# A change to a kernel

A Trainium2 kernel in raw Bass. Each change is traced through the code before it is run; then its result is given, and at the end why.

## The inputs

From the reference program:

~~~python
D_MODEL = 1024
BATCH = 1
SEQ = 256
DEPTH = 2
CHUNK = 64
N_MIXERS = 2
D_FF = 2816
PLE_DIM = 256
S5_GROUP = 16
S5_GROUPS = D_MODEL // S5_GROUP
S5_STATE = 64
SB_HEAD_DIM = 64
SB_HEADS = D_MODEL // SB_HEAD_DIM
Q_BLOCK = 128
N_A = (DEPTH + 1) // 2
N_B = DEPTH // 2
EPS = 1e-6
DT_MIN = 1e-3
DT_MAX = 1e-1
kernel_name = 'hybrid_s5_stickbreaking_macaron'
_drawn_inputs = setup_inputs
def setup_inputs(seed: int = 0) -> dict:
    key = jax.random.key(seed)
    ks = jax.random.split(key, 32)
    f32 = jnp.float32
    nrm = lambda k, shape, s: jax.random.normal(k, shape, f32) * s
    gain = lambda k, shape: 1.0 + 0.02 * jax.random.normal(k, shape, f32)
    d_in = D_MODEL ** -0.5
    a_im0 = math.pi * jnp.arange(S5_STATE, dtype=f32)
    return {
        'x': jax.random.normal(ks[0], (BATCH, SEQ, D_MODEL), f32),
        'p': jax.random.normal(ks[1], (DEPTH, BATCH, SEQ, PLE_DIM), f32),
        'ffn1_norm': gain(ks[2], (DEPTH, D_MODEL)),
        'ffn1_w1': nrm(ks[3], (DEPTH, D_MODEL, D_FF), d_in),
        'ffn1_w3': nrm(ks[4], (DEPTH, D_MODEL, D_FF), d_in),
        'ffn1_w2': nrm(ks[5], (DEPTH, D_FF, D_MODEL), D_FF ** -0.5),
        'mix_norm': gain(ks[6], (DEPTH, D_MODEL)),
        'ffn2_norm': gain(ks[7], (DEPTH, D_MODEL)),
        'ffn2_w1': nrm(ks[8], (DEPTH, D_MODEL, D_FF), d_in),
        'ffn2_w3': nrm(ks[9], (DEPTH, D_MODEL, D_FF), d_in),
        'ffn2_w2': nrm(ks[10], (DEPTH, D_FF, D_MODEL), D_FF ** -0.5),
        'ple_norm': gain(ks[11], (DEPTH, D_MODEL)),
        'ple_proj': nrm(ks[12], (DEPTH, PLE_DIM, D_MODEL), PLE_DIM ** -0.5),
        'ple_gate': nrm(ks[13], (DEPTH, D_MODEL, D_MODEL), d_in),
        's5_w_in': nrm(ks[14], (N_A, D_MODEL, D_MODEL), d_in),
        's5_a_re': -0.5 + 0.01 * jax.random.normal(ks[15], (N_A, S5_GROUPS, S5_STATE), f32),
        's5_a_im': a_im0 + 0.01 * jax.random.normal(ks[16], (N_A, S5_GROUPS, S5_STATE), f32),
        's5_log_dt': jax.random.uniform(ks[17], (N_A, S5_GROUPS), f32,
                                        math.log(DT_MIN), math.log(DT_MAX)),
        's5_b_re': nrm(ks[18], (N_A, S5_GROUPS, S5_STATE, S5_GROUP), (2 * S5_GROUP) ** -0.5),
        's5_b_im': nrm(ks[19], (N_A, S5_GROUPS, S5_STATE, S5_GROUP), (2 * S5_GROUP) ** -0.5),
        's5_c_re': nrm(ks[20], (N_A, S5_GROUPS, S5_GROUP, S5_STATE), S5_STATE ** -0.5),
        's5_c_im': nrm(ks[21], (N_A, S5_GROUPS, S5_GROUP, S5_STATE), S5_STATE ** -0.5),
        's5_d': jax.random.normal(ks[22], (N_A, D_MODEL), f32),
        's5_w_glu': nrm(ks[23], (N_A, D_MODEL, 2 * D_MODEL), d_in),
        'sb_w_qkv': nrm(ks[24], (N_B, D_MODEL, 3 * D_MODEL), d_in),
        'sb_w_o': nrm(ks[25], (N_B, D_MODEL, D_MODEL), d_in),
        'final_norm': gain(ks[26], (D_MODEL,)),
    }
def setup_inputs(seed=0):
    import zlib
    import numpy as np
    out = dict(_drawn_inputs(seed))
    spreads = {}
    factors = {'ffn1_norm': 5.244,
     'mix_norm': 12.838,
     'ffn2_norm': 6.251,
     'ple_norm': 64.0,
     's5_a_re': 64.0,
     's5_b_re': 3.119,
     's5_b_im': 3.188,
     's5_c_re': 3.149,
     's5_c_im': 3.158,
     'final_norm': 7.837}
    for name, (base, spread) in spreads.items():
        noise = np.random.default_rng([zlib.crc32(name.encode()), seed]).standard_normal(out[name].shape)
        drawn = base * np.exp(spread * noise) if base else spread * noise
        out[name] = __import__('jax').numpy.asarray(drawn.astype(out[name].dtype))
    for name, factor in factors.items():
        out[name] = (out[name] * factor).astype(out[name].dtype)
    return out
~~~

## The kernel

This version passes the check below. Parts that the changes do not touch are left out, as marked.

~~~python
from contextlib import ExitStack
import concourse.bass as bass
from concourse import mybir
F32 = mybir.dt.float32
F32R = mybir.dt.float32r
BF16 = mybir.dt.bfloat16
ALU = mybir.AluOpType
ACT = mybir.ActivationFunctionType
P = 128
EPS = 1e-6
HALF = [0, 0, 1, 0, 1, 0, 1, 0, 1, 0]
TURN = 6.28125, 0.0019354820251464844, -1.7484556e-07
ROUND = 12582912.0
class Stage:
    def __init__(self, kind, layer, index, first_chunk, operand, ffn, gates, ples):
        self.kind, self.layer = kind, layer
# ... lines 17 to 26 left out
def plan(kinds):
    stages, n, u, f, e, q = [], 0, 0, 0, 0, 0
    for index, (kind, layer) in enumerate(kinds):
# ... lines 30 to 35 left out
def hybrid_trunk(nc, x, p, ffn1_norm, ffn1_w1, ffn1_w3, ffn1_w2, mix_norm, ffn2_norm, ffn2_w1, ffn2_w3, ffn2_w2,
                 ple_norm, ple_proj, ple_gate, s5_w_in, s5_a_re, s5_a_im, s5_log_dt, s5_b_re, s5_b_im,
                 s5_c_re, s5_c_im, s5_d, s5_w_glu, sb_w_qkv, sb_w_o, final_norm, out, kinds=KINDS):
    _, T, D = x.shape
    DFF = ffn1_w1.shape[2]
    KD = D // P
    TB = T // P
    NG = DFF // 256
    NB = KD // 2
    RING = 3
    stages, n_chunks = plan(kinds)
# ... lines 47 to 49 left out
    H, S = s5_b_re.shape[3], s5_b_re.shape[2]
    NQ = D // (2 * H)
    TAU, NC = 4, T // 4
# ... lines 53 to 58 left out
    with ExitStack() as ctx:
# ... lines 60 to 70 left out
        def sem(name):
            return ctx.enter_context(nc.semaphore(name))
# ... lines 73 to 75 left out
        xT = sb("xT", [P, KD, T])
# ... lines 77 to 85 left out
        gain_rows = sb("gain_rows", [9 * KD, P])
        gain = sb("gain", [P, 9 * KD])
# ... lines 88 to 103 left out
        ident = sb("ident", [P, P])
# ... lines 105 to 110 left out
        w_state_out = sb("w_state_out", [P, 2, NQ, TAU + 1, 2, H])
# ... lines 112 to 122 left out
        tmp = sb("tmp", [P, 2, NQ * 32], at=spot["decay"])
        small = sb("small", [P, 32, NQ], at=spot["p_hi"])
# ... lines 125 to 136 left out
        pairs = [ctx.enter_context(nc.psum_tensor(f"acc{b}", [P, 2, 2, T], F32)) for b in range(NB // 2)]
        acc = [pairs[b // 2][:, b % 2] for b in range(NB)]
        bank = [ctx.enter_context(nc.psum_tensor(f"bank{b}", [P, 2, T], F32)) for b in range(2)]
        stat = ctx.enter_context(nc.psum_tensor("stat", [P, 512], F32))
        misc = ctx.enter_context(nc.psum_tensor("misc", [P, 512], F32))
# ... lines 142 to 148 stand in the diff
        p_landed = sem("p_landed")
        p_turned = sem("p_turned")
# ... lines 151 to 154 left out
        s5_turned, small_ready = sem("s5_turned"), sem("small_ready")
        c_landed, b_landed = sem("c_landed"), sem("b_landed")
        c_turned, c_ready = sem("c_turned"), sem("c_ready")
        angle_ready, lam_squared, inverse_ready = sem("angle_ready"), sem("lam_squared"), sem("inverse_ready")
        phasors_ready = sem("phasors_ready")
        pool_step = sem("pool_step")
        weights_ready = sem("weights_ready")
        dense_ready, halves_placed = sem("dense_ready"), sem("halves_placed")
        state_zeroed, state_first = sem("state_zeroed"), sem("state_first")
# ... lines 164 to 179 left out
        gain_turned = sem("gain_turned")
        gain_ready = sem("gain_ready")
        acc_done = sem("acc_done")
        x_new = sem("x_new")
# ... lines 184 to 228 left out
        def x_bank(g):
            return [acc[1].rearrange("p a t -> p (a t)"), acc[2].rearrange("p a t -> p (a t)")] if g == NB - 1 else \
                [acc[3].rearrange("p a t -> p (a t)"), misc[:, :]]
        y_bank = [stat, acc[0].rearrange("p a t -> p (a t)"), stat, misc]
        def c_half(b, i, e):
            t = acc[b].rearrange("p a t -> p (a t)").rearrange("p (q e h) -> p q e h", e=2, h=H)
            return c_in[S * e:S * e + S, i, 16 * b:16 * b + 16, :], t[S * i:S * i + S, :, e, :]
# ... lines 236 to 242 stand in the diff
        def block_rows(b, c):
            return within[b].rearrange("p (i c) x -> p i c x", c=4)[:, :, c, :]
# ... lines 245 to 249 left out
        out_bank = [bank[0], bank[1], stat.rearrange("p (k t) -> p k t", k=2), misc.rearrange("p (k t) -> p k t", k=2)]
        ple_bank = [acc[2], acc[0], acc[1], acc[2]]
        proj_bank = [bank[0], bank[1], misc.rearrange("p (k t) -> p k t", k=2), acc[3]]
        val_bank = [[t.rearrange("p a t -> p (a t)") for t in pair] for pair in ((bank[0], bank[1]), (acc[2], acc[3]))]
# ... lines 254 to 258 left out
        def _(sp):
# ... lines 260 to 273 left out
            def load_b(i):
                src = (s5_b_re, s5_b_im)[i][0].rearrange("(q e) p h -> (e p) q h", e=2)
                sp.dma_start(b_in[:, i], src).then_inc(b_landed, 16)
# ... lines 277 to 365 left out
        def _(pool):
            pool.memset(ident[:, :], 0.0).then_inc(ident_zeroed, 1)
# ... lines 368 to 374 left out
            def norm(v):
# ... lines 376 to 380 left out
                pool.tensor_tensor(square_sum[:, :, :], squares[:, 0], squares[:, 1], ALU.add).then_inc(sq, 2)
                for b in range(2, last):
                    pool.wait_ge(sq, 4 * v + b)
                    pool.wait_ge(squared, 4 * v + b + 1)
                    pool.tensor_tensor(square_sum[:, :, :], square_sum[:, :, :], squares[:, b % 2], ALU.add)\
                        .then_inc(sq, 1)
                pool.wait_ge(sq, 4 * v + last)
# ... lines 388 to 397 stand in the diff
            pool.memset(ident_b[:, :], 0.0).then_inc(masks_made, 1)
            pool.memset(masked_b[:, :], 0.0).then_inc(masks_made, 1)
# ... lines 400 to 414 left out
            def link(ins):
                links[0] += 1
                ins.then_inc(pool_step, 1)
                pool.wait_ge(pool_step, links[0])
            def tt(o, a, b, op=ALU.mult):
                link(pool.tensor_tensor(o, a, b, op))
            def ts(o, a, m, b):
# ... lines 422 to 442 stand in the diff
                    link(pool.tensor_tensor(skip[r], ident[r, r].unsqueeze(1).broadcast_to([32, KD, 32]),
                                            small[r, 3, 0:KD].unsqueeze(2).broadcast_to([32, KD, 32]), ALU.mult))
# ... lines 445 to 454 stand in the diff
                    tt(o_re, x, y, ALU.subtract)
                    tt(x, a_re, b_im)
                    tt(y, a_im, b_re)
                    tt(o_im, x, y, ALU.add)
# ... lines 459 to 467 stand in the diff
                tt(sm(t0), sm(decay_log), sm(lam_re))
                tt(sm(t1), a_im[1], sm(lam_im))
                tt(sm(fr), sm(t0), sm(t1), ALU.add)
# ... lines 471 to 483 stand in the diff
                def dense_table(i, p_re, p_im, values, signs):
                    p_re, p_im = over(p_re, H), over(p_im, H)
                    for part, op in enumerate(signs):
                        tt(xy[0], p_re, values[:, part])
                        tt(xy[1], p_im, values[:, 1 - part])
                        if part == 0 and i >= 2:
                            pool.wait_ge(halves_placed, 2 * i - 2)
# ... lines 491 to 501 stand in the diff
                pool.memset(within[1][:, :, :], 0.0).then_inc(weights_ready, 1)
                pool.wait_ge(halves_placed, 2 * 2 * TAU)
                for _ in range(2):
                    tt(sm(mag), sm(mag), sm(mag))
                e_re, e_im = sm(E), sm(E + 1)
                product(e_re, e_im, sm(cos), sm(sin), sm(cos), sm(sin), sm(t0), sm(t1))
                product(sm(fr), sm(fi), e_re, e_im, e_re, e_im, sm(t0), sm(t1))
                link(pool.memset(turn_cos[:, :, 0:1], 1.0))
                link(pool.memset(turn_sin[:, :, 0:1], 0.0))
                n, cur, new = 1, (sm(fr), sm(fi)), (e_re, e_im)
                def doubled():
                    xn = [tmp[:, i, 0:NQ * n].rearrange("p (q c) -> p q c", c=n) for i in range(2)]
                    product(turn_cos[:, :, n:2 * n], turn_sin[:, :, n:2 * n], turn_cos[:, :, 0:n], turn_sin[:, :, 0:n],
                            over(cur[0], n), over(cur[1], n), *xn)
                while n < NC:
                    doubled()
                    if 2 * n < NC:
                        product(*new, *cur, *cur, sm(t0), sm(t1))
                    cur, new, n = new, cur, 2 * n
# ... lines 521 to 527 stand in the diff
                    s5_parameters()
                if st.kind == "attn":
                    attention()
        @block.scalar
# ... lines 532 to 538 stand in the diff
                act.wait_ge(raw_landed[slot], uses * 16)
                if not isinstance(n, int) or n >= RING:
                    act.wait_ge(pe_done, n - (RING - 1))
                act.activation(w_hi[:, slot, 0:width], raw[:, slot, 0:width], ACT.Copy).then_inc(hi_done, 1)
# ... lines 543 to 545 left out
            def high_parts(v, u, b):
                act.wait_ge(x_new, 4 * v + b + 1)
                for k in (2 * b, 2 * b + 1):
                    act.activation(op_hi[:, HALF[u], k, :], xT[:, k, :], ACT.Copy,
                                   scale=gain_col(stages[v], k)).then_inc(op_hi_done, 1)
            def square(v, b):
                act.wait_ge(x_new, 4 * v + b + 1)
                if b >= 2 or v > 0:
                    act.wait_ge(squares_used, 4 * v + 2 * (b >= 2))
                act.activation(squares[:, b % 2], xT[:, 2 * b:2 * b + 2, :], ACT.Square).then_inc(squared, 1)
# ... lines 556 to 560 left out
            def ffn(st, nxt):
# ... lines 562 to 567 left out
                def do_g_hi(g, half):
                    act.wait_ge(prod_done, base + g + 1)
                    act.activation(g_hi[:, half], prod[:, :, :], ACT.Copy).then_inc(g_hi_done, 1)
                split(n0 + 3)
# ... lines 572 to 577 stand in the diff
                def part(n, j, g):
                    m = n0 + j - 2
                    if nxt.kind == "s5" and isinstance(n, int):
                        take_turned(n + j - 3 - n0)
                    split_hi(n + j, m % RING, g * 2 + (m // RING + 1))
                    if nxt.kind == "s5" and isinstance(n, int):
# ... lines 584 to 591 stand in the diff
                            zero_state(1)
                        if (g, j) == (4, 2):
                            first_state()
# ... lines 595 to 620 left out
            def ffn_in_two(st, nxt):
                n0, base = st.n0, NG * st.f
                def copy_low(h, n):
                    act.wait_ge(pe_done, n)
                    act.activation(low_part[:, h], pairs[h][:, :, 1, :], ACT.Copy).then_inc(low_copied, 1)
                for g in range(NG):
# ... lines 627 to 642 left out
                    act.activation(g_all[:, 2 * g:2 * g + 2, 0, :], prod[:, :, :], ACT.Copy).then_inc(g_hi_done, 1)
# ... lines 644 to 672 left out
            def s5_in():
                act.wait_ge(s5_landed, 16 * 4)
                act.activation(s5_rows[:, 2, :].rearrange("q (e p) -> q e p", e=2),
                               dt_rows[:, :].unsqueeze(2).broadcast_to([NQ, 2, S]), ACT.Copy).then_inc(rows_spread, 1)
            def s5_take():
                act.wait_ge(s5_turned, 1)
                act.activation(small[:, 2, :], misc[:, P + NQ * 2:P + NQ * 3], ACT.Exp).then_inc(small_ready, 1)
                act.activation(small[:, 0:2, :].rearrange("p i q -> p (i q)"), misc[:, P:P + 2 * NQ], ACT.Copy)\
                    .then_inc(small_ready, 1)
                act.activation(small[:, 3, 0:KD], misc[:, P + NQ * 3:P + NQ * 3 + KD], ACT.Copy).then_inc(small_ready, 1)
            def c_take(b):
# ... lines 684 to 688 left out
                ins.then_inc(c_ready, 1)
            def zero_state(i):
                half = w_state_out[:, 1, 16 * i:16 * i + 16].rearrange("p q t e h -> p (q t e h)")
                act.activation(half.rearrange("p (n c) -> p n c", c=P), zeros_b[:, :].unsqueeze(1).broadcast_to([P, 20, P]),
                               ACT.Copy).then_inc(state_zeroed, 1)
            def first_state():
                act.wait_ge(state_zeroed, 4)
                act.wait_ge(c_ready, 2)
                for e in range(2):
                    r = slice(64 * e, 64 * e + 64)
                    for part in range(2):
                        act.activation(w_state_out[r, part, :, 0, e, :], c_in[r, part], ACT.Copy).then_inc(state_first, 1)
            def place_halves(i):
                act.wait_ge(dense_ready, 2 * i + 2)
                for e in range(2):
                    r = slice(64 * e, 64 * e + 64)
                    o = w_in_state[r, :, :, i, e, :] if i < TAU else w_state_out[r, :, :, i - TAU + 1, e, :]
                    act.activation(o, dense[r, i % 2].rearrange("p i (q h) -> p i q h", h=H), ACT.Copy).then_inc(halves_placed, 1)
            def s5_phasors():
                act.wait_ge(angle_ready, 1)
                act.activation(small[:, 6, :], small[:, 4, :], ACT.Exp).then_inc(phasors_ready, 1)
                act.activation(small[:, 8, :], small[:, 5, :], ACT.Sin).then_inc(phasors_ready, 1)
                act.activation(small[:, 7, :], small[:, 5, :], ACT.Abs).then_inc(rows_spread, 1)
                act.wait_ge(rows_spread, 2)
                act.activation(small[:, 7, :], small[:, 7, :], ACT.Sin, scale=-1.0, bias=half_pi[:, 0:1])\
                    .then_inc(phasors_ready, 1)
            def s5_blocks(c):
# ... lines 716 to 721 left out
                for quad in (2, 3):
                    r = slice(32 * quad, 32 * quad + 32)
                    act.activation(o[r, :, 32 * quad:P], o[0:32, :, 0:P - 32 * quad], ACT.Copy).then_inc(block_taken, 1)
            def take_turned(c):
# ... lines 726 to 730 left out
                act.activation(w_in_state[:, s % 2, 4 * i:4 * i + 4].rearrange("p q t e h -> p (q t e h)"), stat[:, :],
                               ACT.Copy).then_inc(turned_taken, 1)
            def s5(st, nxt):
                n0, zu = st.n0, st.u + 1
                def place(j):
                    act.wait_ge(u_turned, j + 1)
                    act.activation(u_steps[:, 8 * j:8 * j + 8, :].rearrange("p q c -> p (q c)"),
                                   bank[j % 2].rearrange("p a t -> p (a t)"), ACT.Copy).then_inc(u_placed, 1)
# ... lines 739 to 766 left out
            def attention(st, nxt):
# ... lines 768 to 781 left out
                def rounded_drop(h):
# ... lines 783 to 785 left out
                    act.activation(drop_both[:, h % DEPTH, 0], drop[:, h % DEPTH], ACT.Copy).then_inc(drop_hi_done, 1)
# ... lines 787 to 800 left out
                for s in range(STEPS):
# ... lines 802 to 808 left out
                    else:
# ... lines 810 to 815 left out
                        if s >= 3:
                            j = (s - 3) // 2
                            act.wait_ge(o_done, 2 * j + 2)
                            act.activation(op_hi[:, HALF[o_set], j, :], o_bank, ACT.Copy).then_inc(op_hi_done, 1)
                for j in range(NB):
                    split(n0 + 31 + j)
                    prep(nxt.v, nxt.u, [j])
# ... lines 823 to 834 stand in the diff
            if any(o.kind == "s5" for o in stages):
                s5_in()
# ... lines 837 to 839 left out
            for st, nxt in zip(stages, stages[1:] + [None]):
                if st.kind[:3] == "ffn":
                    (ffn_in_two if st.v else ffn)(st, nxt)
                if st.kind == "s5":
                    s5(st, nxt)
# ... lines 845 to 856 left out
        def _(dve):
            def split_lo(n, slot, width=1024):
                dve.wait_ge(hi_done, n + 1)
                dve.tensor_tensor(w_lo[:, slot, 0:width], raw[:, slot, 0:width], w_hi[:, slot, 0:width].bitcast(F32),
                                  ALU.subtract).then_inc(lo_done, 1)
# ... lines 862 to 873 left out
            def stat_mean(v):
                dve.wait_ge(sum_col, v + 1)
                dve.tensor_scalar(mean_sq[:, :], stat[:, 0:TB], 1.0 / D, EPS, ALU.mult, ALU.add).then_inc(mean_ready, 1)
# ... lines 877 to 884 left out
            def residual_from_acc(v, u, f, n):
                dve.wait_ge(x_new, 4 * v)
                for b in range(NB):
                    dve.wait_ge(acc_done, NB * f + b + 1)
                    dve.scalar_tensor_tensor(out=xT[:, 2 * b:2 * b + 2, :], in0=acc[b][:, :, :], scalar=0.5,
                                             in1=xT[:, 2 * b:2 * b + 2, :], op0=ALU.mult, op1=ALU.add)\
                                                 .then_inc(x_new, 1)
# ... lines 892 to 897 left out
            def link(ins, wait=True):
                links[0] += 1
# ... lines 900 to 908 stand in the diff
                def take_a(n, g):
                    dve.wait_ge(pe_done, n + 1)
                    if st.f or not isinstance(g, int) or g:
                        dve.wait_ge(silu_done, base + g)
                    dve.tensor_tensor(a_n[:, :, :], bank[0][:, :, :], r_bc, ALU.mult).then_inc(a_taken, 1)
                def take_b(n, g):
                    dve.wait_ge(pe_done, n + 1)
                    dve.tensor_tensor(b_n[:, :, :], bank[1][:, :, :], r_bc, ALU.mult).then_inc(b_taken, 1)
# ... lines 917 to 920 left out
                    dve.tensor_tensor(prod[:, :, :], silu[:, :, :], b_n[:, :, :], ALU.mult).then_inc(prod_done, 1)
                def do_g_lo(g, half):
                    dve.wait_ge(g_hi_done, base + g + 1)
# ... lines 924 to 939 stand in the diff
                        s5_blocks(n + j - 3 - n0)
                def group(g):
# ... lines 942 to 964 left out
            def ffn_in_two(st, nxt):
# ... lines 966 to 968 left out
                def sum_a(g):
# ... lines 970 to 972 left out
                    dve.tensor_tensor(a_n[:, :, :], pairs[0][:, :, 0, :], low_part[:, 0], ALU.add).then_inc(a_taken, 1)
                def norm_a(g):
                    dve.wait_ge(a_taken, base + g + 1)
                    dve.tensor_tensor(a_n[:, :, :], a_n[:, :, :], r_bc, ALU.mult).then_inc(a_normed, 1)
                def take_b(g):
                    dve.wait_ge(pe_done, n0 + 4 * g + 4)
                    dve.wait_ge(low_copied, copied + 2 * g + 2)
                    dve.tensor_tensor(b_n[:, :, :], pairs[1][:, :, 0, :], low_part[:, 1], ALU.add).then_inc(b_taken, 1)
# ... lines 981 to 983 left out
                    dve.tensor_tensor(prod[:, :, :], silu[:, :, :], b_n[:, :, :], ALU.mult).then_inc(prod_done, 1)
                def low_g(g):
                    dve.wait_ge(g_hi_done, base + g + 1)
                    dve.tensor_tensor(g_all[:, 2 * g:2 * g + 2, 1, :], prod[:, :, :], g_all[:, 2 * g:2 * g + 2, 0, :].bitcast(F32),
                                      ALU.subtract).then_inc(g_lo_done, 1)
                def residual(j):
# ... lines 990 to 992 left out
                    dve.tensor_tensor(b_n[:, :, :], y[:, :, 0, :], low_part[:, j % 2], ALU.add).then_inc(down_summed, 1)
# ... lines 994 to 997 left out
                    dve.wait_ge(x_new, 4 * nxt.v)
                    dve.tensor_tensor(xj, xj, b_n[:, :, :], ALU.add).then_inc(x_new, 1)
# ... lines 1000 to 1030 left out
            def p_low(q):
                dve.wait_ge(p_hi_done, q + 1)
                dve.tensor_tensor(p_lo[:, :, :], misc[:, :].rearrange("p (k t) -> p k t", k=2), p_hi[:, :, :].bitcast(F32),
                                  ALU.subtract).then_inc(p_lo_done, 1)
            def ple(st, nxt):
# ... lines 1036 to 1044 left out
                for j in range(NB):
# ... lines 1046 to 1048 left out
                    dve.tensor_tensor(a_n[:, :, :], ple_bank[j][:, :, :], r_bc, ALU.mult).then_inc(gate_taken, 1)
# ... lines 1050 to 1052 left out
                    dve.tensor_tensor(b_n[:, :, :], proj_bank[j][:, :, :], silu[:, :, :], ALU.mult).then_inc(gated, 1)
# ... lines 1054 to 1083 left out
            def s5(st, nxt):
# ... lines 1085 to 1091 left out
                A, B, C, E = (t.rearrange("p a t -> p (a t)") for t in (a_n, b_n, silu, prod))
# ... lines 1093 to 1105 left out
                def turn_back(g):
# ... lines 1107 to 1113 left out
                    link(dve.tensor_tensor(A, x_re, cos, ALU.mult), wait=False)
                    link(dve.tensor_tensor(B, x_im, sin, ALU.mult), wait=False)
                    link(dve.tensor_tensor(C, x_im, cos, ALU.mult), wait=False)
                    link(dve.tensor_tensor(E, x_re, sin, ALU.mult))
                    link(dve.tensor_tensor(A, A, B, ALU.add), wait=False)
                    dve.tensor_tensor(C, C, E, ALU.subtract).then_inc(x_back, 1)
                def scan(g):
                    cos, sin, fall = tables(g)
                    dve.wait_ge(dve_step, links[0])
                    dve.tensor_tensor_scan(B, fall, A, 0.0, ALU.mult, ALU.add).then_inc(scanned, 1)
                    dve.wait_ge(x_back, g + 1)
                    dve.tensor_tensor_scan(E, fall, C, 0.0, ALU.mult, ALU.add).then_inc(scanned, 1)
                    dve.wait_ge(scanned, 2 * g + 2)
                    link(dve.tensor_tensor(A, B, cos, ALU.mult), wait=False)
# ... lines 1128 to 1130 left out
                    dve.tensor_tensor(s_re, A, C, ALU.subtract).then_inc(state_re, 1)
                    dve.wait_ge(state_re, g + 1)
                    link(dve.tensor_tensor(A, B, sin, ALU.mult), wait=False)
                    link(dve.tensor_tensor(C, E, cos, ALU.mult))
                    dve.tensor_tensor(s_im, A, C, ALU.add).then_inc(state_im, 1)
                for i in range(24):
# ... lines 1137 to 1141 left out
                    if i >= 8:
                        which, j, half = GLU[i - 8]
                        if half and which == OUT:
# ... lines 1145 to 1149 left out
                            dve.tensor_tensor(b_n[:, :, :], y[:, :, :], silu[:, :, :], ALU.mult).then_inc(gated, 1)
                            dve.wait_ge(gated, st.e + j + 1)
                            dve.wait_ge(x_new, 4 * v)
                            xj = xT[:, 2 * j:2 * j + 2, :]
                            dve.tensor_tensor(xj, xj, b_n[:, :, :], ALU.add).then_inc(x_new, 1)
                split(n0 + 26)
                op_low(v, u, NB - 1)
            def attention(st, nxt):
# ... lines 1158 to 1167 left out
                def take_out(j):
                    xj = xT[:, 2 * j:2 * j + 2, :]
                    dve.wait_ge(x_new, 4 * nxt.v)
                    dve.tensor_tensor(xj, xj, out_bank[j][:, :, :], ALU.add).then_inc(x_new, 1)
# ... lines 1172 to 1185 left out
                def low_drop(h):
                    dve.wait_ge(drop_hi_done, h + 1)
                    dve.tensor_tensor(drop_both[:, h % DEPTH, 1], drop[:, h % DEPTH],
                                      drop_both[:, h % DEPTH, 0].bitcast(F32), ALU.subtract).then_inc(drop_lo_done, 1)
                def drop_of(h):
# ... lines 1191 to 1193 left out
                    dve.scalar_tensor_tensor(out=drop[:, h % DEPTH], in0=z_bank[h % Z_BANKS][:, 0:HW], scalar=0.0,
                                             in1=z_log[:, h % DEPTH], op0=ALU.max, op1=ALU.add).then_inc(drop_done, 1)
                for s in range(STEPS):
# ... lines 1197 to 1204 left out
                    else:
# ... lines 1206 to 1209 left out
                        if s >= 3:
                            j = (s - 3) // 2
                            dve.wait_ge(op_hi_done, KD * o_set + j + 1)
                            dve.tensor_tensor(op_lo[:, HALF[o_set], j, :], o_bank, op_hi[:, HALF[o_set], j, :].bitcast(F32),
                                              ALU.subtract).then_inc(op_lo_done, 1)
                for j in range(NB):
                    dve.wait_ge(pe_done, n0 + 29 + j)
# ... lines 1217 to 1228 stand in the diff
            op_low(0, 0, 3)
            split(2)
            for st, nxt in zip(stages, stages[1:] + [None]):
                if st.kind[:3] == "ffn":
                    (ffn_in_two if st.v else ffn)(st, nxt)
                if st.kind == "s5":
                    s5(st, nxt)
# ... lines 1236 to 1239 left out
                if st.kind == "final":
                    stat_mean(st.v)
                    dve.wait_ge(r_ready, st.v + 1)
                    for tb in range(TB):
                        for j in range(NB // 2):
                            dve.wait_ge(out_turned, j + 1)
                            dve.tensor_scalar(rows_in[:, tb, 256 * j:256 * j + 256], acc[j][:, tb, :], r_col[:, tb:tb + 1],
                                              None, ALU.mult).then_inc(out_rows[0], 1)
        @block.tensor
        def _(pe):
# ... lines 1250 to 1294 left out
            def ple(st):
                n0, u = st.n0, st.u
                pe.wait_ge(p_lo_done, st.q + 1)
                for early in (True, False):
                    for kt in range(2):
                        if early:
                            pe.wait_ge(lo_done, n0 + kt + 1)
                        else:
                            pe.wait_ge(x_new, 4 * st.v + 4)
# ... lines 1304 to 1314 left out
            def s5_turn():
# ... lines 1316 to 1319 left out
                pe.transpose(misc[:, P + NQ * 3:P + NQ * 3 + KD], s5_rows[0:KD, 3, :], ident[0:KD, 0:KD]).then_inc(s5_turned, 1)
# ... lines 1321 to 1353 left out
            def s5(st):
# ... lines 1355 to 1441 left out
            def exponent(h):
                zb = z_bank[h % Z_BANKS]
                pe.wait_ge(drop_lo_done, h + 1)
                def add(o, a, b):
# ... lines 1446 to 1541 left out
            def wide(h, m, wh, wl, x, first, last):
# ... lines 1543 to 1545 left out
            def ffn_in_two(st, nxt):
# ... lines 1547 to 1561 left out
                pe.wait_ge(x_new, 4 * v + 2)
                for g in range(NG):
# ... lines 1564 to 1568 left out
                    if g == 0:
                        pe.wait_ge(x_new, 4 * v + 4)
# ... lines 1571 to 1581 left out
                for j in range(NB):
# ... lines 1583 to 1587 left out
                    for c in range(6):
# ... lines 1589 to 1591 left out
                        for kk in kks:
# ... lines 1593 to 1595 left out
                            for m in range(2):
                                cols = slice((kk * 2 + m) * P, (kk * 2 + m + 1) * P)
                                mm = wide(h, m, w_hi[:, n % RING, cols], w_lo[:, n % RING, cols], g_all[:, f], f == 0,
                                          f == 2 * NG - 1)
# ... lines 1600 to 1606 stand in the diff
                                          p_rows[:, tb, kt * P:(kt + 1) * P], ident[:, :])
                mm.then_inc(p_turned, 1)
            def ffn(st, nxt):
# ... lines 1610 to 1627 left out
                if st.v:
                    pe.wait_ge(x_new, 4 * v)
# ... lines 1630 to 1632 left out
                    pe.wait_ge(gate_ready, st.e - 3)
                up(n0, n0, 0, ready=False, hooks={7: s5_turn} if nxt.kind == "s5" else {})
# ... lines 1635 to 1641 stand in the diff
                                              p_rows[:, tb, kt * P:(kt + 1) * P], ident[:, :])
                    mm.then_inc(p_turned, 1)
# ... lines 1644 to 1650 left out
                def whole(g, first=False):
# ... lines 1652 to 1656 left out
                    if first:
                        pe.wait_ge(c_ready, 2)
# ... lines 1659 to 1672 left out
                    if m % 2:
                        mm.then_inc(acc_done, 1)
# ... lines 1675 to 1689 stand in the diff
                    (ffn_in_two if st.v else ffn)(st, nxt)
                if st.kind == "s5":
                    s5(st)
# ... lines 1693 to 1729 left out
~~~

## The check

Each version is built for the chip and then run in the instruction-level simulator with its race detector on. The run must end, and the outputs must be finite and agree with the reference within bounds. A version can fail by a data race, a semaphore race, a deadlock, NaN or inf, wrong values, a read of memory that it has not written, or a refusal by the build. The simulator fills memory that was never written with NaN and refuses most reads of bytes that still belong to an earlier tile. The race detector takes semaphore waits and drains, with what follows from them, as order. Queue order serves between TensorE's matmuls and transposes, except in the row-tile case below; on another engine it does not order a compute instruction's write after an earlier compute instruction's read, whatever the distance. It also counts as data races, when nothing orders them, two engines on one PSUM bank and 32-partition quadrant, reads included; two matmuls from different row tiles of one tiling mode into one bank and quadrant; and two Pool instructions in which different Q7 cores both read or both write the same 16 partitions, the cores being counted from each operand's start partition. A wait on an engine's compute instruction covers its earlier compute instructions. Most reads of SBUF or PSUM bytes last written under another tensor's name are refused, padding included.

## Change 1, to the kernel above

~~~diff
--- before.py
+++ after.py
@@ -142,7 +142,7 @@
         raw_landed = [sem(f"raw_landed{s}") for s in range(RING)]
         hi_done, lo_done, pe_done = sem("hi_done"), sem("lo_done"), sem("pe_done")
         rows_landed = sem("rows_landed")
-        gains_landed = sem("gains_landed")
+        first_gain_landed, gains_landed = sem("first_gain_landed"), sem("gains_landed")
         consts_ready = sem("consts_ready")
         ident_zeroed = sem("ident_zeroed")
         x_turned = sem("x_turned")
@@ -236,7 +236,7 @@
         z_set = [o.u + 1 for o in stages if o.kind == "s5"]
         def peeled(nxt):
             return 3 if nxt.kind == "s5" else 1
-        HALVES_AT = [(3, 3), (3, 6), (4, 4), (5, 2), (5, 5), (6, 4), (7, 2), (7, 6)]
+        HALVES_AT = [(2, 5), (3, 2), (3, 6), (4, 4), (5, 2), (5, 6), (6, 4), (7, 2)]
         def block_at(c):
             i = c - (CHUNKS["ffn1"] - 4 - NQ // 2 + 1)
             return i if 0 <= i < NQ // 2 else None
@@ -388,10 +388,6 @@
                 pool.tensor_tensor(square_sum[:, 0], square_sum[:, 0], square_sum[:, 1], ALU.add).then_inc(sum_ready, 1)
                 pool.wait_ge(mean_ready, v + 1)
                 pool.tensor_tensor(r_col[:, :], mean_sq[:, :], minus_half[:, :], ALU.pow).then_inc(r_ready, 1)
-                if v == 0 and any(o.kind == "s5" for o in stages):
-                    s5_angles()
-                    s5_skip()
-                    pool.memset(w_state_out[:, 0, NQ // 2:], 0.0).then_inc(state_zeroed, 1)
             pool.wait_ge(consts_ready, 5)
             pool.memset(minus_tri[:, :].bitcast(F32), -1.0).then_inc(masks_made, 1)
             pool.memset(minus_ones[:, :].bitcast(F32), -1.0).then_inc(masks_made, 1)
@@ -422,21 +418,6 @@
                 link(pool.tensor_scalar(o, a, m, b, ALU.mult, ALU.add))
             def sm(i):
                 return small[:, i, :]
-            def s5_angles():
-                lam_re, lam_im, dt, decay_log, angle, t0, t1, t2 = (sm(i) for i in (0, 1, 2, 4, 5, 11, 12, 13))
-                pool.wait_ge(small_ready, 3)
-                link(pool.tensor_scalar(lam_re, lam_re, -1e-4, None, ALU.min))
-                tt(t1, lam_re, lam_re)
-                tt(t2, lam_im, lam_im)
-                pool.tensor_tensor(t2, t1, t2, ALU.add).then_inc(lam_squared, 1)
-                tt(angle, lam_im, dt)
-                tt(decay_log, lam_re, dt)
-                ts(t0, angle, 1.0 / (2 * 3.141592653589793), ROUND)
-                link(pool.tensor_scalar(t0, t0, -ROUND, None, ALU.add))
-                for part in TURN:
-                    link(pool.tensor_scalar(t1, t0, -part, None, ALU.mult))
-                    tt(angle, angle, t1, ALU.add)
-                pool.tensor_scalar(angle, angle, 3.1415925, -3.1415925, ALU.min, ALU.max).then_inc(angle_ready, 1)
             def s5_skip():
                 for quad in range(4):
                     r = slice(32 * quad, 32 * quad + 32)
@@ -445,10 +426,7 @@
             def s5_parameters():
                 lam_re, lam_im, dt, skip_col, decay_log, angle, mag, cos, sin, fr, fi, t0, t1, t2 = range(14)
                 A, F, E = 14, 22, 0
-                pool.wait_ge(inverse_ready, 1)
                 pool.wait_ge(phasors_ready, 3)
-                pool.wait_ge(b_landed, 16 * 2)
-                pool.wait_ge(c_ready, 2)
                 def product(o_re, o_im, a_re, a_im, b_re, b_im, x, y):
                     tt(x, a_re, b_re)
                     tt(y, a_im, b_im)
@@ -459,9 +437,20 @@
                 a_re = [None] + [sm(A + j) for j in range(4)]
                 a_im = [None] + [sm(A + 4 + j) for j in range(4)]
                 f_re, f_im = [sm(F + j) for j in range(4)], [sm(F + 4 + j) for j in range(4)]
-                wide = [tmp[:, i, 0:3 * NQ].rearrange("p (j q) -> p j q", j=3) for i in range(2)]
-                def alike(x, n):
-                    return x.unsqueeze(1).broadcast_to([P, n, NQ])
+                a_all = small[:, A:A + 8, :].rearrange("p (i j) q -> p i j q", i=2)
+                f_all = small[:, F:F + 8, :].rearrange("p (i j) q -> p i j q", i=2)
+                def complex_product(o, a, b_re, b_im, xy):
+                    x, y = xy
+                    tt(x, a, b_re)
+                    tt(y, a, b_im)
+                    tt(o[:, 0], x[:, 0], y[:, 1], ALU.subtract)
+                    tt(o[:, 1], x[:, 1], y[:, 0], ALU.add)
+                def scratch_of(n):
+                    xy = [tmp[:, i, 0:2 * n * NQ].rearrange("p (i j q) -> p i j q", i=2, j=n) for i in range(2)]
+                    return xy if n > 1 else [t[:, :, 0, :] for t in xy]
+                def alike(x, n=1):
+                    return x.unsqueeze(1).broadcast_to([P, 2, NQ]) if n == 1 else \
+                        x.unsqueeze(1).unsqueeze(1).broadcast_to([P, 2, n, NQ])
                 tt(a_re[1], sm(mag), sm(cos))
                 tt(a_im[1], sm(mag), sm(sin))
                 link(pool.tensor_scalar(sm(decay_log), a_re[1], -1.0, None, ALU.add))
@@ -471,13 +460,12 @@
                 tt(sm(t0), a_im[1], sm(lam_re))
                 tt(sm(t1), sm(decay_log), sm(lam_im))
                 tt(sm(fi), sm(t0), sm(t1), ALU.subtract)
+                pool.wait_ge(inverse_ready, 1)
                 tt(f_re[0], sm(fr), sm(t2))
                 tt(f_im[0], sm(fi), sm(t2))
-                product(a_re[2], a_im[2], a_re[1], a_im[1], a_re[1], a_im[1], sm(t0), sm(t1))
-                product(small[:, A + 2:A + 4, :], small[:, A + 6:A + 8, :], small[:, A:A + 2, :], small[:, A + 4:A + 6, :],
-                        alike(a_re[2], 2), alike(a_im[2], 2), *(x[:, 0:2] for x in wide))
-                product(small[:, F + 1:F + 4, :], small[:, F + 5:F + 8, :], small[:, A:A + 3, :], small[:, A + 4:A + 7, :],
-                        alike(f_re[0], 3), alike(f_im[0], 3), *wide)
+                complex_product(a_all[:, :, 1, :], a_all[:, :, 0, :], alike(a_re[1]), alike(a_im[1]), scratch_of(1))
+                complex_product(a_all[:, :, 2:4, :], a_all[:, :, 0:2, :], alike(a_re[2], 2), alike(a_im[2], 2), scratch_of(2))
+                complex_product(f_all[:, :, 1:4, :], a_all[:, :, 0:3, :], alike(f_re[0], 3), alike(f_im[0], 3), scratch_of(3))
                 def over(x, n):
                     return x.unsqueeze(2).broadcast_to([P, NQ, n])
                 xy = [tmp[:, i, 0:NQ * H].rearrange("p (q h) -> p q h", h=H) for i in range(2)]
@@ -491,11 +479,14 @@
                         o = dense[:, i % 2, part].rearrange("p (q h) -> p q h", h=H)
                         pool.tensor_tensor(o, xy[0], xy[1], op).then_inc(dense_ready, 1)
                         pool.wait_ge(dense_ready, 2 * i + part + 1)
+                pool.wait_ge(b_landed, 16 * 2)
+                pool.wait_ge(c_ready, 2)
                 for tau in range(TAU):
                     dense_table(tau, f_re[TAU - 1 - tau], f_im[TAU - 1 - tau], b_in, (ALU.subtract, ALU.add))
                 pool.wait_ge(state_zeroed, 4)
                 for j in range(1, TAU + 1):
                     if j == TAU:
+                        s5_skip()
                         pool.memset(within[0][:, :, :], 0.0).then_inc(weights_ready, 1)
                     dense_table(TAU + j - 1, a_re[j], a_im[j], c_in, (ALU.add, ALU.subtract))
                 pool.wait_ge(state_first, 4)
@@ -521,7 +512,8 @@
                 ts(decay[:, :, :], over(sm(mag), NC), 1.0, 0.0)
                 pool.memset(decay[:, :, 0:1], 0.0).then_inc(turns_ready, 1)
             link(pool.memset(w_in_state[:, :, :, :, :, :], 0.0))
-            pool.memset(w_state_out[:, 0, 0:NQ // 2], 0.0).then_inc(state_zeroed, 1)
+            for i in range(2):
+                pool.memset(w_state_out[:, 0, 16 * i:16 * i + 16], 0.0).then_inc(state_zeroed, 1)
             for st in stages:
                 norm(st.v)
                 if st.v == 0 and any(o.kind == "s5" for o in stages):
@@ -532,7 +524,7 @@
         def _(act):
             for i, src in enumerate(norms):
                 act.dma_start(gain_rows[2 * i * KD:2 * (i + 1) * KD, :], src.rearrange("l (k p) -> (l k) p", p=P))\
-                    .then_inc(gains_landed, 16)
+                    .then_inc(gains_landed if i else first_gain_landed, 16)
             act.dma_start(gain_rows[8 * KD:9 * KD, :], final_norm.rearrange("(k p) -> k p", p=P))\
                 .then_inc(gains_landed, 16)
             def split_hi(n, slot, uses, width=1024):
@@ -572,6 +564,7 @@
                 s5_take()
                 split(n0 + 4)
                 c_take(0)
+                s5_phasors()
                 split(n0 + 5)
                 c_take(1)
                 do_silu(0)
@@ -584,8 +577,6 @@
                         s5_blocks(n + j - 3 - n0)
                         if (g, j) in HALVES_AT:
                             place_halves(HALVES_AT.index((g, j)))
-                        if (g, j) == (1, 4):
-                            s5_phasors()
                         if (g, j) == (2, 3):
                             zero_state(0)
                         if (g, j) == (2, 6):
@@ -823,12 +814,17 @@
             act.preload_act_table_set("exp_and_others")
             split(0)
             act.wait_ge(gain_turned, 1)
-            act.activation(gain[:, :], misc[:, 0:9 * KD], ACT.Copy).then_inc(gain_ready, 1)
+            act.activation(gain[:, 0:KD], misc[:, 0:KD], ACT.Copy).then_inc(gain_ready, 1)
             act.wait_ge(gain_ready, 1)
             high_parts(0, 0, 0)
             high_parts(0, 0, 1)
             split(1)
+            act.wait_ge(x_turned, 4)
+            act.wait_ge(x_new, 3)
+            act.activation(xT[:, 6:8, :], acc[3][:, :, :], ACT.Copy).then_inc(x_new, 1)
             high_parts(0, 0, 2)
+            act.wait_ge(gain_turned, 2)
+            act.activation(gain[:, KD:9 * KD], misc[:, KD:9 * KD], ACT.Copy).then_inc(gain_ready, 1)
             high_parts(0, 0, 3)
             square(0, 0)
             square(0, 1)
@@ -900,9 +896,25 @@
                 ins.then_inc(dve_step, 1)
                 if wait:
                     dve.wait_ge(dve_step, links[0])
+            lam_re, lam_im, dt, decay_log, angle, t0, t1, t2 = (small[:, i, :] for i in (0, 1, 2, 4, 5, 11, 30, 13))
+            def s5_angles():
+                dve.wait_ge(small_ready, 3)
+                link(dve.tensor_tensor(angle, lam_im, dt, ALU.mult), wait=False)
+                link(dve.tensor_scalar(lam_re, lam_re, -1e-4, None, ALU.min))
+                link(dve.tensor_scalar(t0, angle, 1.0 / (2 * 3.141592653589793), ROUND, ALU.mult, ALU.add), wait=False)
+                link(dve.tensor_tensor(decay_log, lam_re, dt, ALU.mult))
+                link(dve.tensor_scalar(t0, t0, -ROUND, None, ALU.add))
+                for part in TURN:
+                    link(dve.scalar_tensor_tensor(out=angle, in0=t0, scalar=-part, in1=angle, op0=ALU.mult, op1=ALU.add))
+                dve.tensor_scalar(angle, angle, 3.1415925, -3.1415925, ALU.min, ALU.max).then_inc(angle_ready, 1)
+            def s5_squares():
+                dve.tensor_tensor(t1, lam_re, lam_re, ALU.mult).then_inc(lam_squared, 1)
+                dve.tensor_tensor(t2, lam_im, lam_im, ALU.mult).then_inc(lam_squared, 1)
             def s5_inverse():
-                dve.wait_ge(lam_squared, 1)
-                dve.reciprocal(small[:, 13, :], small[:, 13, :]).then_inc(inverse_ready, 1)
+                dve.wait_ge(lam_squared, 2)
+                dve.tensor_tensor(t2, t1, t2, ALU.add).then_inc(lam_squared, 1)
+                dve.wait_ge(lam_squared, 3)
+                dve.reciprocal(t2, t2).then_inc(inverse_ready, 1)
             r_bc = r_row[:, :].unsqueeze(1).broadcast_to([P, 2, T])
             def ffn(st, nxt):
                 n0, base, v = st.n0, NG * st.f, st.v
@@ -924,16 +936,17 @@
                     dve.tensor_tensor(g_lo[:, half], prod[:, :, :], g_hi[:, half].bitcast(F32), ALU.subtract)\
                         .then_inc(g_lo_done, 1)
                 split(n0 + 3)
+                s5_angles()
                 split(n0 + 4)
                 stat_mean(v)
+                s5_squares()
                 stat_diag(v)
+                s5_inverse()
                 stat_row(v)
                 dve.wait_ge(r_row_ready, v + 1)
                 take_a(n0 + 1, 0)
                 split(n0 + 5)
                 take_b(n0 + 3, 0)
-                if nxt.kind == "s5":
-                    s5_inverse()
                 def part(n, j):
                     split_lo(n + j, (n0 + j - 2) % RING)
                     if nxt.kind == "s5" and isinstance(n, int):
@@ -1217,12 +1230,15 @@
                     take_out(j)
                     split(n0 + 31 + j)
                     op_low(nxt.v, nxt.u, j)
-            for b in range(NB):
+            def x_take(b):
                 dve.wait_ge(x_turned, b + 1)
                 dve.tensor_copy(xT[:, 2 * b:2 * b + 2, :], acc[b][:, :, :]).then_inc(x_new, 1)
+            x_take(0)
+            x_take(1)
             split(0)
             dve.wait_ge(gain_ready, 1)
             op_low(0, 0, 0)
+            x_take(2)
             op_low(0, 0, 1)
             split(1)
             op_low(0, 0, 2)
@@ -1600,7 +1616,7 @@
                         mm.then_inc(pe_done, 1)
             def turn_p(q):
                 pe.wait_ge(p_landed, 16 * (q + 1))
-                pe.wait_ge(gain_ready, 1)
+                pe.wait_ge(gain_ready, 2)
                 for kt in range(2):
                     for tb in range(TB):
                         mm = pe.transpose(misc[:, kt * T + tb * P:kt * T + (tb + 1) * P],
@@ -1635,7 +1651,7 @@
                 pe.wait_ge(x_new, 4 * v + 4)
                 if nxt.kind == "ple":
                     pe.wait_ge(p_landed, 16 * (nxt.q + 1))
-                    pe.wait_ge(gain_ready, 1)
+                    pe.wait_ge(gain_ready, 2)
                     for kt in range(2):
                         for tb in range(TB):
                             mm = pe.transpose(misc[:, kt * T + tb * P:kt * T + (tb + 1) * P],
@@ -1675,15 +1691,20 @@
                 pe.matmul(bank[0][:, 0, 0:2], zeros_b[:, :], zeros_b[:, 0:2], start=True, stop=True).then_inc(pe_done, 2)
             pe.wait_ge(consts_ready, 5)
             pe.wait_ge(rows_landed, 16 * TB)
+            def turn_gains(R):
+                pe.transpose(misc[:, 0:R], gain_rows[0:R, :], ident[0:R, 0:R]).then_inc(gain_turned, 1)
             for k in range(KD):
+                if k == 4:
+                    pe.wait_ge(first_gain_landed, 16)
+                    turn_gains(2 * KD)
                 for tb in range(TB):
                     mm = pe.transpose(acc[k // 2][:, k % 2, tb * P:(tb + 1) * P], rows_in[:, tb, k * P:(k + 1) * P],
                                       ident[:, :])
                 if k % 2:
                     mm.then_inc(x_turned, 1)
-            pe.wait_ge(gains_landed, 16 * 5)
-            R = 9 * KD
-            pe.transpose(misc[:, 0:R], gain_rows[0:R, :], ident[0:R, 0:R]).then_inc(gain_turned, 1)
+            pe.wait_ge(gains_landed, 16 * 4)
+            pe.wait_ge(gain_ready, 1)
+            turn_gains(9 * KD)
             pe.wait_ge(masks_made, 7)
             for st, nxt in zip(stages, stages[1:] + [None]):
                 if st.kind[:3] == "ffn":
~~~

### Trace

1. Hunks in order.
   - `gains_landed` splits; the first norm DMA now uses `first_gain_landed`.
   - `HALVES_AT` moves earlier.
   - Pool loses `s5_angles`, the early `s5_skip` and the late `w_state_out` memset.
   - `s5_parameters` drops three opening waits and places them later. Its products become `complex_product` over `small` slots 14..29 with `tmp` scratch.
   - `s5_skip` moves to `j == TAU`; both `w_state_out` memsets go before the norms.
   - ACT: `s5_phasors` moves up, `gain` is copied from `misc` in two parts, and ACT copies `acc[3]` into `xT[:, 6:8]`.
   - DVE gains `s5_angles`, `s5_squares` and a two-step inverse; `x_take(2)` moves.
   - PE: two `turn_gains`, and `gain_ready` waits of 2.

2. Gain counts. There are four norm DMAs and one final. The first goes to `first_gain_landed` (16), leaving 3 + 1 = 4 for `gains_landed`, and PE waits `16 * 4`. `turn_gains(16)` reads rows 0..15, all from the first DMA, and `gain[:, 0:8]` takes layer 0. The 72-row turn reads everything after both waits.

3. Does bank `misc` collide? PE writes it at k = 4, and ACT reads after `gain_turned` 1. PE writes again only after `gain_ready` 1, and ACT reads columns 8..71 after `gain_turned` 2. `turn_p` waits `gain_ready` 2. `s5_turn` also writes `misc`; it is hooked at 7 in the first `up`, whose wait lines are left out. ACT issues the second gain copy before `high_parts(0, 0, 3)`, so any wait for operand tile 6 or 7 covers that read. On the printed lines no conflict appears.

4. Who reads the new gain columns on ACT without a wait? The first reader is `high_parts` of stage 1, behind `x_new` >= 5. That value needs DVE after `acc_done`, hence PE after all the stage-0 operands, hence ACT instructions later than the gain copy. The same-engine read is ordered by that chain. The stage-0 columns sit behind `wait_ge(gain_ready, 1)`.

5. `x_new` has two writers. DVE raises it to 1, 2, 3; ACT executes `wait_ge(x_new, 3)` before raising it to 4. No value below 4 can come from ACT, and DVE's next increment waits on 4. `high_parts(0, 0, 3)` and the squares wait for 4. `op_low` of block 3 reads ACT's bytes after `op_hi_done`, a later ACT instruction. `acc[3]` is a whole bank, read after `x_turned` 4; PE overwrites it only after the first projection.

6. Start-up cycle? DVE does takes 0 and 1, then `split(0)`, `gain_ready` 1, `op_low` block 0 and take 2. ACT gives `hi_done`, `gain_ready` and the blocks 0 and 1 high parts with only `x_new` 2 needed, then waits for 3. PE's second turn needs `gains_landed` 64 and `gain_ready` 1. No cycle.

7. DVE angles. The tuple binds t0 = slot 11, t1 = slot 30, t2 = slot 13. `small` has 32 slots, and 30 lies beyond F's 22..29. `small_ready` 3 covers ACT's writes. Angle and lam_re are written, then step 2 is waited; t0 and decay_log, then step 4; then 5 and one wait per TURN part. The sign `(-part)*t0 + angle` matches the old pair. The last instruction carries `angle_ready`, which covers decay_log and lam_re for ACT and, through `phasors_ready`, for Pool.

8. Does Pool, now started before `inverse_ready`, touch DVE's live slots? Its early writes go to 14, 18, 4, 11, 12, 9 and 10. DVE still uses 0, 1, 30 and 13, and only reads 0 and 1. Slot 11 was last read before `angle_ready`. Slot 4's ACT read is covered by `phasors_ready`. Slot 13 is read after the moved `inverse_ready` wait, and slots 0 and 1 are overwritten later still. DVE waits `lam_squared` 2 and then 3 around its sum and reciprocal, so those same-engine reads are ordered.

9. Complex arithmetic. x = (ar·br, ai·br) and y = (ar·bi, ai·bi), so x0 − y1 and x1 + y0 are right. `a_all` index 1 gets a², 2:4 get (a, a²)·a², and f 1:4 get (a, a², a³)·f0. Largest scratch is 2·3·32 = 192 of 1024 columns. Operands have at most three free dims, and the Trainium skill's note on VectorE operand state gives that tensor-tensor layout three 3-D patterns; broadcasts have step 0. Every step is linked.

10. Moved waits. `b_landed` and `c_ready` stand before the first `dense_table`, the first printed use of `b_in` or `c_in`. `tmp` is now written earlier; its spot's tenants are left out. The `phasors_ready` chain already follows `s5_turned`.

11. Tables against placement. Table 2 waits `halves_placed` 2 from (2,5); table 3 waits 4 from (3,2). `state_zeroed` reaches 2 from Pool plus the two from ACT, the last by group 2 or shortly after, before place(3) at (4,4). Table 7 waits 12, met at (5,6). place(7) at (7,2) waits 16. No cycle; all j values were already visited.

12. `s5_skip` reads slot 3, untouched by Pool and written before `phasors_ready`. It precedes the memset that raises `weights_ready`, so a consumer waiting on that is covered. That consumer's lines are left out.

13. ACT's early `s5_phasors` needs DVE angles, which need only `split(3)` and ACT's earlier `s5_take`. DVE's `split(4)` needs ACT's, issued before the phasors. Both proceed.

14. The riskiest new access is Pool's early use of `small` beside DVE's squares; slot 30 and the moved `inverse_ready` wait close it. Residual risk lies in unseen waits on `misc`, `tmp` and `skip`. The forecast is a pass.

Verdict before the run: it passes the check (chance of passing: 80 in 100).

### Result

The version passed the check. It also gave the right result on a Trainium2 chip.

## Why change 1 passed

A near version failed with a data race:

~~~text
RaceCondition: Single-core race (core 0)
WRITE(small_98) without proper synchronization with prior op READ(small_98) which is DVE instruction #31, but this WRITE is only synchronized with DVE instructions through #26.
Prior Instruction I-3357 : DVE TensorTensor wait:S[lam_squared]>=2 out=[dt.float32@small_98_set+416:[[1024, 128], [1, 32]]] in=[dt.float32@small_98_set+384:[[1024, 128], [1, 32]], dt.float32@small_98_set+416:[[1024, 128], [1, 32]]] op=AluOpType.add  update:S[lam_squared]++1
[cut]
~~~

From that version to this one:

~~~diff
--- before.py
+++ after.py
@@ -487,7 +487,7 @@
                 for j in range(1, TAU + 1):
                     if j == TAU:
+                        s5_skip()
                         pool.memset(within[0][:, :, :], 0.0).then_inc(weights_ready, 1)
                     dense_table(TAU + j - 1, a_re[j], a_im[j], c_in, (ALU.add, ALU.subtract))
-                s5_skip()
                 pool.wait_ge(state_first, 4)
                 pool.memset(within[1][:, :, :], 0.0).then_inc(weights_ready, 1)
@@ -897,5 +897,5 @@
                 if wait:
                     dve.wait_ge(dve_step, links[0])
-            lam_re, lam_im, dt, decay_log, angle, t0, t1, t2 = (small[:, i, :] for i in (0, 1, 2, 4, 5, 11, 12, 13))
+            lam_re, lam_im, dt, decay_log, angle, t0, t1, t2 = (small[:, i, :] for i in (0, 1, 2, 4, 5, 11, 30, 13))
             def s5_angles():
                 dve.wait_ge(small_ready, 3)
~~~

Change 1 moves the angle work, the squares and their sum to DVE, where the reciprocal already ran, and moves Pool's `wait_ge(inverse_ready, 1)` from the head of `s5_parameters` to just before `tt(f_re[0], sm(fr), sm(t2))`. Before that wait Pool is ordered after DVE's work through `stat_mean` only, by `mean_ready`, and after the angle work also by `angle_ready` and then `phasors_ready`, while DVE may still have the squares, sum and reciprocal to run. Pool's scratch `t1` is slot 12, written by `tt(sm(t1), a_im[1], sm(lam_im))` ahead of the wait. What keeps this right is DVE's own tuple, which binds `t1` to slot 30. Pool's named slots end at 29, so slot 30 is left alone. Slot 13, which both engines use, is first touched by Pool after `inverse_ready`.

The near version bound DVE's `t1` to 12. Its message shows the DVE add reading `+384` and `+416`, which are slots 12 and 13 at 32 columns each. The write is ordered only through DVE #26, and the read is #31. The cut message does not name the writer; the `sm(t1)` line is the likely one.

In the original kernel the squares and sum ran on Pool in linked order, and the opening `inverse_ready` wait covered DVE's reciprocal. The rule, from the message, is that a write needs a wait reaching the other engine's last read.

The trace in hindsight. The forecast was right. Step 8 decided it: it lists Pool's early writes, 12 among them, and DVE's live slots 0, 1, 30 and 13, and finds that no early write hits a live slot. Step 7 had read slot 30 from the tuple and placed it beyond F's 22 to 29. Recounted: `gains_landed` 3 + 1 = 4, scratch 192 of 1024 columns, and table 7's wait of 12 met by place(5) at (5,6).

Steps 3, 10 and 12 rested partly on left-out lines (the first `up`, the tenants of `tmp`'s spot, the consumer of `skip`), and step 5's claim about when PE overwrites `acc[3]` did too. The pass settles these doubts for the checker, and the chip run gave the right result.

To carry over. When work moves to another engine and a wait moves later in the consumer, list every scratch slot the consumer writes before the wait's new place, and check each against the slots the other engine still reads, its temporaries included.
